# A change to a kernel

A Trainium2 kernel in raw Bass. Each change is traced through the code before it is run; then its result is given, and at the end why.

## The inputs

From the reference program:

~~~python
D_MODEL = 1024
BATCH = 1
SEQ = 1024
DEPTH = 1
DEC_BATCH = 8
DEC_SEQ = 4
PAST_LEN = 4096
PAGE_SIZE = 128
HEAD_DIM = 64
N_GROUPS = 3
HEADS_PER_GROUP = 4
N_HEADS = N_GROUPS * HEADS_PER_GROUP
D_ATT = N_HEADS * HEAD_DIM
D_ATT_OUT = HEADS_PER_GROUP * HEAD_DIM
WINDOWS = (128, 512, 2048)
DILATIONS = (1, 4, 16)
C_CONV = D_MODEL
CONV_WIDTH = 31
D_FF = -(-8 * D_MODEL // (3 * 256)) * 256
N_IN = 3 * D_ATT + 2 * C_CONV + 2 * D_MODEL
RMS_EPS = 1e-6
LN_EPS = 1e-5
NEG_INF = -1e30
ATT_SCALE = HEAD_DIM ** -0.5
kernel_name = "dilated_window_conformer_conv_gated_hybrid_step"
_drawn_inputs = setup_inputs
def setup_inputs(seed: int = 0) -> dict:
    key = jax.random.key(seed)
    ks = jax.random.split(key, 24)
    f32 = jnp.float32
    nrm = lambda k, shape, scale: jax.random.normal(k, shape, f32) * scale
    lens = [min(w, PAST_LEN) for w in WINDOWS]
    return {
        "x_prompt": nrm(ks[0], (BATCH, SEQ, D_MODEL), 1.0),
        "x_sample": nrm(ks[1], (DEC_BATCH, DEC_SEQ, D_MODEL), 1.0),
        "cache_kv_w128": nrm(ks[2], (DEPTH, DEC_BATCH, lens[0], 2, HEADS_PER_GROUP, HEAD_DIM), 1.0),
        "cache_kv_w512": nrm(ks[3], (DEPTH, DEC_BATCH, lens[1], 2, HEADS_PER_GROUP, HEAD_DIM), 1.0),
        "cache_kv_w2048": nrm(ks[4], (DEPTH, DEC_BATCH, lens[2], 2, HEADS_PER_GROUP, HEAD_DIM), 1.0),
        "state_conv": nrm(ks[5], (DEPTH, DEC_BATCH, CONV_WIDTH - 1, C_CONV), 0.5),
        "norm_mix_w": 1.0 + nrm(ks[6], (DEPTH, D_MODEL), 0.02),
        "w_in": nrm(ks[7], (DEPTH, D_MODEL, N_IN), D_MODEL ** -0.5),
        "q_norm_w": 1.0 + nrm(ks[8], (DEPTH, HEAD_DIM), 0.02),
        "k_norm_w": 1.0 + nrm(ks[9], (DEPTH, HEAD_DIM), 0.02),
        "w_att": nrm(ks[10], (DEPTH, D_ATT_OUT, D_MODEL), D_ATT_OUT ** -0.5),
        "conv_w": nrm(ks[11], (DEPTH, CONV_WIDTH, C_CONV), CONV_WIDTH ** -0.5),
        "conv_b": nrm(ks[12], (DEPTH, C_CONV), 0.02),
        "conv_ln_w": 1.0 + nrm(ks[13], (DEPTH, C_CONV), 0.02),
        "conv_ln_b": nrm(ks[14], (DEPTH, C_CONV), 0.02),
        "w_conv_out": nrm(ks[15], (DEPTH, C_CONV, D_MODEL), C_CONV ** -0.5),
        "w_out": nrm(ks[16], (DEPTH, D_MODEL, D_MODEL), D_MODEL ** -0.5),
        "norm_ffn_w": 1.0 + nrm(ks[17], (DEPTH, D_MODEL), 0.02),
        "w_gate_up": nrm(ks[18], (DEPTH, D_MODEL, 2 * D_FF), D_MODEL ** -0.5),
        "w_down": nrm(ks[19], (DEPTH, D_FF, D_MODEL), D_FF ** -0.5),
    }
def setup_inputs(seed=0):
    import zlib
    import numpy as np
    out = dict(_drawn_inputs(seed))
    spreads = {}
    factors = {'q_norm_w': 8.0,
     'k_norm_w': 3.685,
     'conv_b': 4.033,
     'conv_ln_w': 6.61,
     'conv_ln_b': 8.0,
     'norm_ffn_w': 4.034}
    for name, (base, spread) in spreads.items():
        noise = np.random.default_rng([zlib.crc32(name.encode()), seed]).standard_normal(out[name].shape)
        drawn = base * np.exp(spread * noise) if base else spread * noise
        out[name] = __import__('jax').numpy.asarray(drawn.astype(out[name].dtype))
    for name, factor in factors.items():
        out[name] = (out[name] * factor).astype(out[name].dtype)
    return out
~~~

## The kernel

This version passes the check below. Parts that the changes do not touch are left out, as marked.

~~~python
from contextlib import ExitStack
import concourse.bass as bass
from concourse import mybir
F32 = mybir.dt.float32
F32R = mybir.dt.float32r
ALU = mybir.AluOpType
ACT = mybir.ActivationFunctionType
AX_X = mybir.AxisListType.X
ds = bass.ds
P = 128
D = 1024
SEQ = 1024
DEC_B, DEC_S = 8, 4
NS = DEC_B * DEC_S
T = SEQ + NS
NCH = 3
CH = T // NCH
PC2 = SEQ - 2 * CH
KT = D // P
HD = 64
NG, NH = 3, 4
GW = NH * HD
# ... lines 23 to 25 left out
CW = 31
HIST = CW - 1
SEG = HIST + DEC_S
ULEN = HIST + SEQ + DEC_B * SEG
DFF = 2816
FT = DFF // P
SCALE = HD ** -0.5
# ... lines 33 to 40 left out
QKV0 = GLU0 + 2 * KT
GATE0 = QKV0 + 6 * NG
CO0 = GATE0 + 2 * KT
# ... lines 44 to 49 left out
DNG = 2 * NT
RING = 2 * NCH
NSLOT = NCH * (ATT0 - GATE0)
CO_SLOT = NCH * 2 * KT
# ... lines 54 to 68 stand in the diff
SW = 256 + 8
def build(nc, a):
    ctx = ExitStack()
    base = (nc.sbuf_base + 63) // 64 * 64
    cursor = [base]
    def at(name, shape, dt, offset):
        return nc.alloc_sbuf_tensor_at(name, shape, dt, offset=offset)
# ... lines 76 to 82 left out
    ident = perm("ident", [P, P])
# ... lines 84 to 98 left out
    REG = KT * T * 4
    S1, S2, S3, S4, S5 = (R0 + i * REG for i in range(5))
# ... lines 101 to 124 left out
    kc = [at(f"kc{i}", [P, DEC_S, GW], F32, B0 + i * DEC_S * GW * 4) for i in range(3)]
# ... lines 126 to 129 left out
    o3 = at("o3", [P, NG, KT, SW], F32, U0)
    pt = at("pt", [P, 2 * NH, P], F32, U0 + 6 * T * 4)
    rowt = at("rowt", [P, NG, 2, P], F32, U0 + 6 * T * 4)
    cur2 = [U0 + 6 * T * 4 + 2 * NH * P * 4]
    def reg(name, shape, dt=F32):
        n = 4
        for x in shape[1:]:
            n *= x
        t = at(name, shape, dt, cur2[0])
        cur2[0] += (n + 31) // 32 * 32
        return t
    sc = reg("sc", [P, NG, P])
    nmx = reg("nmx", [P, NH])
    sst = reg("sst", [P, 4])
    assert cur2[0] <= U0 + 6 * ULEN * 4
    ob2 = [reg(f"ob2{i}", [P, SW]) for i in range(3)]
    qb = [reg(f"qb{i}", [P, DEC_S, GW]) for i in range(2)]
    assert cur2[0] <= U0 + KT * ULEN * 4
    cw = [at(f"cw{i}", [P, KT, NH], F32, U0 + KT * ULEN * 4 - 2048 + i * 128) for i in range(8)]
    cur2 = [U0 + KT * ULEN * 4]
    srows = reg("srows", [P, 3, GW])
    pb = reg("pb", [P, NH, 2 * P])
    kvv = reg("kvv", [P, KT, GW])
    assert cur2[0] <= nc.sbuf_usable_end
# ... lines 154 to 162 stand in the diff
    ha = at("ha", [P, KT, T], F32, S2)
    hhi = at("hhi", [P, KT, T], F32R, S1)
    hlo = at("hlo", [P, KT, T], F32R, S2)
    sga = [at(f"sga{i}", [P, KT, CH], F32, o) for i, o in enumerate((S4 + 28160, S4))]
    othi = at("othi", [P, 2, T], F32R, S4 + KT * CH * 4)
    otlo = at("otlo", [P, 2, T], F32R, S4 + KT * CH * 4 + 2 * T * 4)
    assert KT * CH * 4 + 4 * T * 4 <= 28160 and 28160 + KT * CH * 4 <= S5 + 2 * T * 4 - S4
    WO = [S5 + 2 * T * 4, S4]
# ... lines 171 to 174 left out
    x1s = at("x1s", [NS, D], F32, WO[0] + 2 * KT * 512 * 4)
    assert WO[0] + 2 * KT * 512 * 4 + D * 4 <= nc.sbuf_usable_end
# ... lines 177 to 184 left out
    ps = ctx.enter_context(nc.psum_tensor("ps", [P, 8, 512], F32))
    def sem(name):
        return ctx.enter_context(nc.semaphore(name))
    s_const, s_wb, s_ident, s_mats, s_qkw = (sem(n) for n in ("s_const", "s_wb", "s_ident", "s_mats", "s_qkw"))
    s_ut, s_urow = sem("s_ut"), sem("s_urow")
    s_x = [sem(f"s_x{t}") for t in range(KT + 1)]
    s_ss, s_rs, s_xs, s_tr, s_ahi, s_alo = (sem(n) for n in ("s_ss", "s_rs", "s_xs", "s_tr", "s_ahi", "s_alo"))
    s_vt, s_vec, s_stt, s_stu, s_pad = (sem(n) for n in ("s_vt", "s_vec", "s_stt", "s_stu", "s_pad"))
    s_raw = [sem(f"s_raw{i}") for i in range(2)]
    s_hi, s_lo, s_pe = sem("s_hi"), sem("s_lo"), sem("s_pe")
    s_z = [sem(f"s_z{i}") for i in range(2)]
    s_zfd = [sem(f"s_zfd{i}") for i in range(2)]
    s_g, s_gfd, s_a, s_af = (sem(n) for n in ("s_g", "s_gfd", "s_a", "s_af"))
    s_ufree = sem("s_ufree")
    s_sig, s_conv = sem("s_sig"), sem("s_conv")
    s_sq, s_ssr, s_msr, s_sqrt = sem("s_sq"), sem("s_ssr"), sem("s_msr"), sem("s_sqrt")
    s_ztd, s_zta = sem("s_ztd"), sem("s_zta")
    s_zst = [sem(f"s_zst{i}") for i in range(2)]
    s_utail, s_pexp0 = sem("s_utail"), sem("s_pexp0")
    s_ln = {n: sem(f"ln_{n}") for n in ("mean", "cen", "sq", "var", "root", "norm", "act")}
    move_rows = []
    s_kvt, s_kva, s_kvd, s_srows = (sem(n) for n in ("s_kvt", "s_kva", "s_kvd", "s_srows"))
    s_vin = [sem(f"s_vin{g}") for g in range(NG)]
    s_qk = [sem(f"s_qk{g}") for g in range(NG)]
    s_kvo = [sem(f"s_kvo{g}") for g in range(NG)]
    s_S, s_max, s_P, s_PT, s_pta, s_ptd, s_O, s_Oe = (sem(n) for n in ("s_S", "s_max", "s_P", "s_PT", "s_pta", "s_ptd", "s_O", "s_Oe"))
    s_ost = [sem(f"s_ost{i}") for i in range(4)]
# ... lines 212 to 219 stand in the diff
    s_sga = [sem(f"s_sga{c}") for c in range(NCH)]
    s_ht, s_hhi, s_hlo = sem("s_ht"), sem("s_hhi"), sem("s_hlo")
    s_wo = [[sem(f"s_wo{h}{q}") for q in range(4)] for h in range(2)]
    s_woh, s_wol, s_nfw = sem("s_woh"), sem("s_wol"), sem("s_nfw")
    s_xo, s_xadd, s_rs2, s_n, s_nT, s_nhi, s_nlo = (sem(n) for n in ("s_xo", "s_xadd", "s_rs2", "s_n", "s_nT", "s_nhi", "s_nlo"))
    s_sil, s_gt, s_ahi2, s_alo2 = sem("s_sil"), sem("s_gt"), sem("s_ahi2"), sem("s_alo2")
    s_up, s_dn, s_add, s_yst = sem("s_up"), sem("s_dn"), sem("s_add"), sem("s_yst")
    s_out, s_cache = sem("s_out"), sem("s_cache")
# ... lines 228 to 235 left out
    def finished(eng, n):
# ... lines 237 to 245 left out
        elif n < ATT0:
            eng.wait_ge(s_g, NCH * (n - GATE0 + 1))
# ... lines 248 to 256 left out
    ATT_BLOCKS = [(g, b) for g in range(NG) for b in range(KT)]
    NB = len(ATT_BLOCKS)
# ... lines 259 to 262 left out
    MOVE_BASE = [sum(NMOVE[:g]) for g in range(NG + 1)]
    MOVES_ACT = [sum((NMOVE[x] + 1) // 2 for x in range(g)) for g in range(NG + 1)]
    MOVES_DVE = [sum(NMOVE[x] // 2 for x in range(g)) for g in range(NG + 1)]
    NKVO = [2 + DEC_B, 2 * 4 + DEC_B, 2 * 16 + DEC_B]
    def block_at(q, lag):
        for g in range(NG):
            if 0 <= q - lag - BLOCK_SLOT[g] < KT:
                return g * KT + q - lag - BLOCK_SLOT[g]
# ... lines 271 to 277 stand in the diff
    scr_z = a["scr_z"]
    def win_cols(c0):
        return w_in[:, ds(c0, P)].rearrange("(k p) f -> p k f", p=P)
    scr_q, scr_o = a["scr_q"], a["scr_o"]
    NOUT_C = 1 + DEC_B
    NCACHE = 2 * DEC_B + 4 * DEC_B + 1
# ... lines 284 to 305 left out
    def _(sp):
        def load(slot, src, wait_lo=None):
            if wait_lo is not None:
# ... lines 309 to 311 left out
        for t in range(KT):
            sp.dma_start(xtok[:, t, :], a["x_prompt"][0, t * P:(t + 1) * P, :]).then_inc(s_x[t], 16)
            if t == 0:
                sp.dma_start(wb[:, :], a["norm_mix_w"].partition_broadcast(P).rearrange("q a d -> q (a d)")).then_inc(s_wb, 16)
                sp.dma_start(ident[:, :], a["c_ident"]).then_inc(s_ident, 16)
# ... lines 317 to 319 left out
        sp.dma_start(xtok[0:NS, KT, :], a["x_sample"].rearrange("b s d -> (b s) d")).then_inc(s_x[KT], 16)
        sp.dma_start(vrow[0:CW, :], a["conv_w"][0]).then_inc(s_const, 16)
        for i, n in enumerate(("conv_b", "conv_ln_w", "conv_ln_b", "norm_ffn_w")):
            sp.dma_start(vrow[CW + i:CW + i + 1, :], a[n]).then_inc(s_const, 16)
# ... lines 324 to 330 left out
        with nc.allow_non_contiguous_dma(reason="128 weights"):
            for i, n in enumerate(("q_norm_w", "k_norm_w")):
                for h in range(2):
                    sp.dma_start(qkw[HD * h:HD * h + HD, i:i + 1], a[n].rearrange("a d -> d a")).then_inc(s_qkw, 16)
# ... lines 335 to 362 left out
        def tail_stores(x):
# ... lines 364 to 366 left out
            else:
                for b in range(DEC_B):
                    sp.dma_start(a["conv_sample"][0, b, HIST - DEC_S:HIST, :], urows[DEC_S * b:DEC_S * b + DEC_S, :]).then_inc(s_out, 16)
        def kv_stores(g):
            sp.wait_ge(s_kva, MOVES_ACT[g + 1])
            sp.wait_ge(s_kvd, MOVES_DVE[g + 1])
            sp.dma_start(scr_q[g].rearrange("k r d -> r k d"), srows[0:NS, :, :]).then_inc(s_srows, 16)
            for k, rows in enumerate((krows, kvv)):
# ... lines 375 to 380 left out
                else:
                    for r in range(16):
                        sp.dma_start(out[r:SEQ:16, :], rows[HD * (r % 2):HD * (r % 2) + HD, r // 2, :]).then_inc(s_kvo[g], 16)
            for b in range(DEC_B):
                sp.dma_start(a[f"kv_sample{g}"][0, b, WIN[g] - DEC_S:WIN[g]].rearrange("t k h d -> t (k h d)"),
                             srows[DEC_S * b:DEC_S * b + DEC_S, 1:3, :].rearrange("p k d -> p (k d)")).then_inc(s_kvo[g], 16)
        def block_store(n):
            g, b = ATT_BLOCKS[n]
            row = out_row(n)
            sp.wait_ge(s_Oe, n + 1)
            if g == 0:
                sp.dma_start(scr_o[0, b * P:b * P + P, :], row[:, :]).then_inc(s_ost[n % 4], 16)
            elif g == 1:
                r0 = b // 2 + 512 * (b % 2)
                sp.dma_start(scr_o[1, r0:r0 + 509:4, :], row[:, :]).then_inc(s_ost[n % 4], 16)
            else:
                for h in range(2):
                    sp.dma_start(scr_o[2, 2 * b + h:SEQ:16, :], row[HD * h:HD * h + HD, :]).then_inc(s_ost2[b % 3], 16)
        def partial_loads():
            sp.wait_ge(s_S, NB)
# ... lines 401 to 405 left out
            sp.dma_start(o3[:, :, :, :], scr_o.rearrange("x (t p) c -> p x t c", p=P)).then_inc(s_o12, 16)
        def row_loads():
            sp.wait_ge(s_PT, NB)
            sp.wait_ge(s_O, NB)
            sp.wait_ge(s_srows, 16 * NG)
            for g in range(NG):
                rows = scr_q[g].rearrange("k r (h d) -> k (r h) d", h=NH)
                for k in range(2):
                    sp.dma_start(rowqk[:, g, k, :], rows[k]).then_inc(s_row, 16)
                    sp.dma_start(rowv[:, g, k, :], rows[2]).then_inc(s_row, 16)
        def conv_gate_load(j):
            if j < 2:
                sp.wait_ge(s_zst[j % 2], 16 * (ATT0 - KT - QKV0) // 2)
# ... lines 419 to 429 left out
        def wo_load(h):
            for q in range(4):
                src = a["w_out"][0][q * 256:(q + 1) * 256, h * 512:(h + 1) * 512].rearrange("(k p) f -> p k f", p=P)
                sp.dma_start(woraw[h][:, 2 * q:2 * q + 2, :], src).then_inc(s_wo[h][q], 16)
# ... lines 434 to 453 left out
        for jj in range(ATT0 - GATE0):
            if 2 * KT < jj < 3 * KT - 1:
                conv_gate_load(jj - 2 * KT + 1)
            for q in range(NCH * jj, NCH * jj + NCH):
# ... lines 458 to 461 left out
                for g in range(NG):
                    if q == MOVE_SLOT[g] + 2:
                        kv_stores(g)
                    if g and q == BLOCK_SLOT[g - 1] + KT + 1:
                        attention_loads(g)
                n = block_at(q, 2)
                if n is not None:
                    block_store(n)
                if q % NCH == 1:
# ... lines 471 to 481 stand in the diff
                store(GATE0 + jj)
            if jj == 2 * KT - 1:
                conv_gate_load(0)
# ... lines 485 to 493 left out
        wo_load(1)
# ... lines 495 to 506 left out
    def _(pool):
# ... lines 508 to 517 left out
        for b in range(DEC_B):
            pool.wait_ge(s_lo, 4 * b + 3)
            cache_copy(1, b)
        def cache_tile(n, kind, g, b):
            c = a[caches[g]][0, b, :, kind].rearrange("t h d -> t (h d)")
            if n >= 3 and n - 3 < NB:
                pool.wait_ge(s_sc, n - 3 + 1)
            elif n >= 3:
                pool.wait_ge(s_kcf, n - 3 - NB + 1)
            if g == 0:
                pool.dma_start(kc[n % 3][:, DEC_S - 1, :], c).then_inc(s_kc[n % 3], 16)
            else:
                pool.dma_start(kc[n % 3][:, :, :], c.rearrange("(i r) d -> i r d", r=DIL[g])[:, 0:DEC_S, :]).then_inc(s_kc[n % 3], 16)
        pool.wait_ge(s_ln["norm"], NCH)
# ... lines 532 to 537 stand in the diff
                pool.wait_ge(s_prod, n - 1)
# ... lines 539 to 545 stand in the diff
                cache_copy(2, b, q, 4)
        pool.dma_start(a["conv_sample"][0, :, 0:HIST - DEC_S, :], a["state_conv"][0, :, DEC_S:HIST, :]).then_inc(s_cache, 16)
    NC0 = 5 + 2
    TURN_BANKS = (6, 7, 2, 5)
    @block.tensor
    def _(pe):
        def split_products(out, w, k, rhs_hi, rhs_lo, first, last):
# ... lines 553 to 556 left out
            return pe_mm(out, wl, rhs_hi, start=False, stop=last)
# ... lines 558 to 639 left out
        def dense(q):
# ... lines 641 to 644 left out
            if jj == 0:
                pe.wait_ge(s_zfd[0], NCH * (GATE0 // 2 - 1) + c + 1)
# ... lines 647 to 663 left out
        def move(g, i):
# ... lines 665 to 670 left out
            bank = 3 + i % 5
# ... lines 672 to 687 left out
        def moves(g, part):
            if part == 0:
                if g == 0:
                    pe.wait_ge(s_urow, 2)
                    pe.wait_ge(s_zfd[1], NCH * GATE0 // 2)
                elif g == 1:
                    pe.wait_ge(s_Oe, KT)
# ... lines 695 to 699 left out
        def scores(n):
            g, b = ATT_BLOCKS[n]
            if b == 0:
                pe.wait_ge(s_kva, MOVES_ACT[g + 1])
                pe.wait_ge(s_kvd, MOVES_DVE[g + 1])
            if n >= 1:
                pe.wait_ge(s_max, n)
            w = 2 * P if two_key_blocks(g, b) else P
            k0 = (b + 1) * P - w
            for h in range(NH):
                r = slice(HD * (h % 2), HD * (h % 2) + HD)
                mm = nc.tensor.matmul(ps[:, 3 + h % 2, (h // 2) * 256:(h // 2) * 256 + w], qk[r, h // 2, b * P:(b + 1) * P],
                                      qk[r, 2 + h // 2, k0:k0 + w], start=True, stop=True)
            mm.then_inc(s_S, 1)
# ... lines 714 to 725 left out
        def weighted_sums(n):
# ... lines 727 to 729 left out
            if n >= 1:
                pe.wait_ge(s_Oe, n)
            nk = 2 if two_key_blocks(g, b) else 1
            for h in range(NH):
                for x in range(nk):
                    mm = nc.tensor.matmul(ps[:, 7, h * HD:(h + 1) * HD], pt[:, x * NH + h, :],
                                          kvv[:, b + 1 - nk + x, h * HD:(h + 1) * HD], start=x == 0, stop=x == nk - 1)
            mm.then_inc(s_O, 1)
        def ln_mean(c):
            if c == 0:
                pe.wait_ge(s_conv, 1)
                pe.wait_ge(s_Oe, 2 * KT)
# ... lines 742 to 744 left out
        def ln_var(c):
            pe.wait_ge(s_ln["sq"], c + 1)
            if c == 2:
                pe.wait_ge(s_ln["root"], 1)
            for k in range(KT):
                mm = nc.tensor.matmul(ps[:, 6 + c % 2, 0:CH], allmean[:, :], lsq[:, k, :], start=k == 0, stop=k == KT - 1)
# ... lines 751 to 761 stand in the diff
                pe.wait_ge(s_sc, DEC_B * (g + 1))
                nc.tensor.transpose(ps[:, 5 + g, 0:P], sc[:, g, :], ident[:, :])
                nc.tensor.matmul(ps[:, 5 + g, P:2 * P], rowt[0:HD, g, 0, :], rowt[0:HD, g, 1, :], start=True, stop=True).then_inc(s_snew, 1)
        def row_probs():
            pe.wait_ge(s_pexp, 1)
            for g in range(NG):
                for x in range(2):
                    mm = nc.tensor.transpose(ps[:, 4 + g, x * P:(x + 1) * P], prow[:, g, x * P:(x + 1) * P], ident[:, :])
            mm.then_inc(s_ppT, 1)
# ... lines 771 to 777 stand in the diff
                w = NH if g else NH * DEC_S
                col = b * NH * DEC_S + s * NH
                for hp in range(2):
                    mm = nc.tensor.matmul(ps[:, 3, hp * P + col:hp * P + col + w], kc[m % 3][:, s if g else DEC_S - 1, hp * P:(hp + 1) * P],
                                          ptr[:, g, 0, col:col + w], start=n == 0 and hp == 0 and s == 0, stop=False, skip_group_check=True)
            mm.then_inc(s_kcf, 1)
        def new_values():
            for g in range(NG):
                for hp in range(2):
                    mm = nc.tensor.matmul(ps[:, 3, hp * P:(hp + 1) * P], rowv[:, g, :, :].rearrange("p a d -> p (a d)"), ptr[:, g, 1, :],
                                          start=False, stop=g == NG - 1, skip_group_check=True)
            mm.then_inc(s_pv, 1)
        def combined_turns():
            pe.wait_ge(s_comb, 1)
# ... lines 792 to 798 stand in the diff
            if q == CO_SLOT:
                first_conv_out()
            elif q >= CO_SLOT + NCH or q < CO_SLOT:
# ... lines 802 to 816 stand in the diff
            if 0 <= q - LN_SLOT < NCH:
# ... lines 818 to 833 stand in the diff
        def unit_free(r):
            if r < RING:
                if r < NCH:
# ... lines 837 to 882 left out
        def up(i, t, after=None):
# ... lines 884 to 928 left out
    def _(act):
        def split_hi(slot, n, z2, first=False):
# ... lines 931 to 935 left out
            nc.scalar.copy(whi[slot][:, :], raw[slot][:, :]).then_inc(s_hi, 1)
# ... lines 937 to 968 left out
        for g in range(NG):
            for i in range(6):
                m = QKV0 + 6 * g + i
                s = m % 2
                for c in range(NCH):
                    if 1 <= i <= 4:
                        q = 12 * g + NCH * (i - 1) + c
                        act.wait_ge(s_ssr, q + 1)
                        if i > 1:
                            act.wait_ge(s_ztd, NCH * (m - 2 - QKV0) + c + 1)
# ... lines 979 to 985 left out
        def split_at(n):
            act.wait_ge(s_raw[n % 2], 16 * (n // 2) + 16)
            finished(act, n - 2)
            act.copy(whi[n % 2][:, :], raw[n % 2][:, :]).then_inc(s_hi, 1)
        def tails_out(x):
            act.wait_ge(s_ut, x + 1)
            row = urow if x == 0 else urows
            n = HIST if x == 0 else NS
            act.copy(row[:, :].rearrange("p (a b) -> p a b", a=2), ps[0:n, 6:8, :]).then_inc(s_urow, 1)
        def gate(q):
# ... lines 996 to 998 left out
            act.wait_ge(s_zst[m % 2], 16 * ((m - QKV0) // 2))
            act.activation(zt[m % 2][:, cols(c)], z(0, c), ACT.Sigmoid).then_inc(s_zta, 1)
        def move_out(eng, g, i, sem_):
# ... lines 1002 to 1005 left out
            bank = 3 + i % 5
# ... lines 1007 to 1017 left out
            (eng.copy if eng is act else nc.vector.tensor_copy)(dst, src).then_inc(sem_, 1)
        move_rows.append(move_out)
        def exps(n):
# ... lines 1021 to 1023 left out
            row = out_row(n)
            for h in range(NH):
                last = act.activation(pb[:, h, 0:w], pb[:, h, 0:w], ACT.Exp, bias=nmx[:, h:h + 1], scale=SCALE,
                                      accum_out=row[:, GW + NH + h:GW + NH + h + 1])
            last.then_inc(s_P, 1)
        def probs_out(n):
# ... lines 1030 to 1033 left out
            if two_key_blocks(g, b):
                act.copy(pt[:, NH:2 * NH, :], ps[:, 6, :].rearrange("p (h q) -> p h q", h=NH)).then_inc(s_pta, 1)
            else:
                act.copy(pt[:, 2:NH, :], ps[:, 6, 0:2 * P].rearrange("p (h q) -> p h q", h=2)).then_inc(s_pta, 1)
        def outputs(n):
            act.wait_ge(s_O, n + 1)
            act.copy(out_row(n)[:, 0:GW], ps[:, 7, 0:GW]).then_inc(s_Oe, 1)
# ... lines 1041 to 1058 left out
        def conv_hi():
            act.wait_ge(s_g, CO_SLOT)
            act.drain()
            for k in range(KT):
                act.copy(shi[:, k, :], conv[:, k, :]).then_inc(s_shi, 1)
        def wo_hi(h, q):
            act.wait_ge(s_wo[h][q], 16)
            act.copy(wohi[h][:, 2 * q:2 * q + 2, :], woraw[h][:, 2 * q:2 * q + 2, :]).then_inc(s_woh, 1)
        def turned_out(x):
            act.wait_ge(s_oT, x + 1)
            act.copy(othi[:, x // 2, (x % 2) * 512:(x % 2) * 512 + 512], ps[:, 4 + x, :]).then_inc(s_oTh, 1)
        tails_out(0)
        for q in range(NSLOT):
            if q < CO_SLOT:
# ... lines 1073 to 1080 stand in the diff
            n = block_at(q, 1)
            if n is not None:
                probs_out(n)
# ... lines 1084 to 1089 stand in the diff
                        move_out(act, g, i, s_kva)
                if q == MOVE_SLOT[g] + 1:
                    for i in range(6, NMOVE[g], 2):
                        move_out(act, g, i, s_kva)
            if 1 <= q - LN_SLOT <= NCH:
                ln_root(q - LN_SLOT - 1)
            if 0 <= q - LN_SLOT < NCH:
                ln_square(q - LN_SLOT)
# ... lines 1098 to 1112 stand in the diff
                act.wait_ge(s_cd, 1)
                for g in range(NG):
                    last = act.activation(cw[g + 1][:, :, :], cw[g + 1][:, :, :], ACT.Exp, scale=SCALE)
                last.then_inc(s_cw, 1)
            if q == TURN_SLOT:
                act.wait_ge(s_pv, 1)
                for h in range(NH):
                    r = slice(HD * (h % 2), HD * (h % 2) + HD)
                    src = ps[r, 3, (h // 2) * P:(h // 2 + 1) * P].rearrange("p (x h) -> p x h", h=NH)[:, :, h]
                    last = act.copy(othi[r, h // 2, SEQ:T], src)
                last.then_inc(s_oTh, 1)
                for x in range(4):
                    turned_out(x)
            if 0 <= q - WO_SLOT < 4:
                wo_hi(0, q - WO_SLOT)
        split_at(ATT0 + 1)
        def att_hi(i):
            act.wait_ge(s_ht, i + 1)
            act.copy(hhi[:, i % KT, cols(i // KT)], sga[i // KT % 2][:, i % KT, :]).then_inc(s_hhi, 1)
# ... lines 1132 to 1143 left out
        def norm_hi(t):
            n = rows_of(t)
            for h in range(2):
                act.wait_ge(s_nT, 2 * t + h + 1)
                act.copy(nhi[:, 4 * h:4 * h + 4, t * P:t * P + n], ps[:, 6 + h, 0:4 * n].rearrange("p (k n) -> p k n", k=4)).then_inc(s_nhi, 1)
# ... lines 1149 to 1153 left out
        def ffn_up(i):
            n0 = up_job(i)
            for t in range(2):
# ... lines 1157 to 1162 left out
                for c in range(NCH):
                    act.wait_ge(s_gt, 2 * NCH * i + NCH * t + c + 1)
                    act.copy(achi[i % 2][:, t, cols(c)], sil[t][:, cols(c)]).then_inc(s_ahi2, 1)
# ... lines 1166 to 1172 left out
    def _(dve):
        V = nc.vector
# ... lines 1175 to 1181 left out
        def scale(t):
# ... lines 1183 to 1186 left out
            V.scalar_tensor_tensor(xtok[0:n, t, :], xtok[0:n, t, :], rs9[0:n, t:t + 1], wb[0:n, :], ALU.mult, ALU.mult).then_inc(s_xs, 1)
# ... lines 1188 to 1202 left out
        def conv_params():
            dve.wait_ge(s_vt, 1)
            V.tensor_copy(vec[:, :, :], ps[:, 6, 0:KT * NVEC].rearrange("p (k v) -> p k v", k=KT)).then_inc(s_vec, 1)
            for k in range(KT):
                dve.wait_ge(s_stt, k + 1)
                V.tensor_copy(u[:, k, HIST + SEQ:].rearrange("p (b r) -> p b r", b=DEC_B)[:, :, 0:HIST],
                              ps[:, 7 - k % 2, 0:DEC_B * HIST].rearrange("p (b r) -> p b r", b=DEC_B)).then_inc(s_stu, 1)
        def tap(k, tau):
# ... lines 1211 to 1214 left out
            return V.scalar_tensor_tensor(dst, src, w, dst, ALU.mult, ALU.add)
        for j in range(KT):
            split_lo(0, 2 * j + 2, j + 1)
            for c in range(NCH):
# ... lines 1219 to 1221 left out
                last = V.tensor_tensor(u[:, j, HIST + c * CH:HIST + c * CH + n], z(0, c)[:, 0:n], sg[:, c * CH:c * CH + n], ALU.mult)
                if c == 2:
                    last = V.tensor_tensor(u[:, j, HIST + SEQ:].rearrange("p (b r) -> p b r", b=DEC_B)[:, :, HIST:SEG],
                                           z(0, c)[:, n:CH].rearrange("p (b s) -> p b s", b=DEC_B),
                                           sg[:, SEQ:T].rearrange("p (b s) -> p b s", b=DEC_B), ALU.mult)
                last.then_inc(s_zfd[0], 1)
                dve.drain().then_inc(s_zfd[1], 1)
# ... lines 1229 to 1235 stand in the diff
                      u[:, :, HIST + SEQ:].rearrange("p k (b r) -> p k b r", b=DEC_B)[:, :, :, HIST:SEG]).then_inc(s_utail, 1)
        def sample_conv(j):
            us = u[:, j, HIST + SEQ:].rearrange("p (b r) -> p b r", b=DEC_B)
            win = bass.AP(us.tensor, us.offset, [us.ap[0], [SEG, DEC_B], [1, DEC_S], [1, CW]])
            wv = vec[:, j, 0:CW]
            wr = bass.AP(wv.tensor, wv.offset, [wv.ap[0], [0, DEC_B], [0, DEC_S], [1, CW]])
            dve.drain()
            V.tensor_tensor(sprod[:, :, :, :], win, wr, ALU.mult)
            dve.drain()
            V.tensor_reduce(conv[:, j, SEQ:T], sprod[:, :, :, :].rearrange("p b s w -> p (b s) w"), AX_X, ALU.add)
            dve.drain()
            return V.tensor_scalar(conv[:, j, SEQ:T], conv[:, j, SEQ:T], vec[:, j, V_B:V_B + 1], None, ALU.add)
        dve.wait_ge(s_qkw, 16 * 4)
        dve.wait_ge(s_mats, 16 * 5)
        def qkv_out(m, c):
# ... lines 1251 to 1253 left out
            if m - QKV0 >= 2:
                dve.wait_ge(s_zst[s], 16 * ((m - QKV0) // 2))
            dve.wait_ge(s_z[s], NCH * (m // 2) + c + 1)
            for (dst, src), (_, r) in zip(permuted(g, zt[s], z(s, c), c), permuted(g, zt[s], rsb[:, cols(c)], c)):
                if i < 4:
                    last = V.scalar_tensor_tensor(dst, src, qkw[:, i // 2:i // 2 + 1], r, ALU.mult, ALU.mult)
                else:
                    last = V.tensor_copy(dst, src)
            last.then_inc(s_ztd, 1)
            dve.drain().then_inc(s_zfd[s], 1)
        for g in range(NG):
            for i in range(6):
                m = QKV0 + 6 * g + i
# ... lines 1267 to 1276 stand in the diff
                split_lo(m % 2, m + 2, m // 2 + 1)
        for c in range(NCH):
            qkv_out(GATE0 - 1, c)
        def maxima(n):
            g, b = ATT_BLOCKS[n]
            dve.wait_ge(s_S, n + 1)
            if n >= 1:
                dve.wait_ge(s_PT, n)
            if n == 0:
                dve.wait_ge(s_out, 16 * NOUT_C)
            if 4 <= n < 2 * KT:
                dve.wait_ge(s_ost[n % 4], 16 * (n // 4))
            if n >= 2 * KT + 3:
                dve.wait_ge(s_ost2[b % 3], 32 * (b // 3))
            w = 2 * P if two_key_blocks(g, b) else P
            mask = (band[:, :] if w == 2 * P else band[:, P:2 * P]) if g < 2 else pair[:, :]
            row = out_row(n)
            for h in range(NH):
                V.tensor_tensor_reduce(pb[:, h, 0:w], ps[:, 3 + h % 2, (h // 2) * 256:(h // 2) * 256 + w], mask, 1.0, -3e38,
                                       ALU.add, ALU.max, row[:, GW + h:GW + h + 1])
            dve.drain()
            V.tensor_scalar(nmx[:, :], row[:, GW:GW + NH], -SCALE, None, ALU.mult).then_inc(s_max, 1)
        def probs_in(n):
            g, b = ATT_BLOCKS[n]
            dve.wait_ge(s_PT, n + 1)
            if n >= 1:
                dve.wait_ge(s_O, n)
            w = NH if two_key_blocks(g, b) else 2
            V.tensor_copy(pt[:, 0:w, :], ps[:, 5, 0:w * P].rearrange("p (h q) -> p h q", h=w)).then_inc(s_ptd, 1)
# ... lines 1306 to 1310 left out
        def ln_norm(c):
            dve.wait_ge(s_ln["root"], c + 1)
            V.tensor_tensor(conv[:, :, cols(c)], conv[:, :, cols(c)], over_rows(lrs[:, :]), ALU.mult).then_inc(s_ln["norm"], 1)
# ... lines 1314 to 1322 stand in the diff
            dve.wait_ge(s_snew, NG)
            V.tensor_tensor(prow[:, :, :], ps[:, 5:5 + NG, 0:2 * P], smask[:, :, :], ALU.add)
            dve.drain()
            V.tensor_reduce(sst[:, 0:1], prow[:, :, :].rearrange("p g k -> p (g k)"), AX_X, ALU.max)
            dve.drain()
            V.tensor_scalar(sst[:, 1:2], sst[:, 0:1], -SCALE, None, ALU.mult).then_inc(s_prow, 1)
        def row_norm():
# ... lines 1330 to 1332 left out
            V.tensor_scalar(prow[:, :, :], prow[:, :, :], sst[:, 3:4], None, ALU.mult).then_inc(s_pexp, 1)
        rows = [o3[:, x] for x in range(NG)]
        mx = [r[:, :, GW:GW + NH] for r in rows]
        def combine_max():
# ... lines 1337 to 1341 left out
            for g in range(NG):
                last = V.tensor_tensor(cw[g + 1][:, :, :], mx[g], cw[0][:, :, :], ALU.subtract)
            last.then_inc(s_cd, 1)
        def combine_weights():
# ... lines 1346 to 1349 left out
            V.tensor_tensor(cw[4][:, :, :], cw[4][:, :, :], cw[5][:, :, :], ALU.add)
            dve.drain()
            V.tensor_tensor(cw[4][:, :, :], cw[4][:, :, :], cw[6][:, :, :], ALU.add)
# ... lines 1353 to 1355 left out
            for g in range(NG):
                V.tensor_tensor(cw[g + 1][:, :, :], cw[g + 1][:, :, :], cw[7][:, :, :], ALU.mult)
            dve.drain()
        def combine_group(g):
            for h in range(NH):
                f = cw[g + 1][:, :, h:h + 1].to_broadcast([P, KT, HD])
                src = rows[g][:, :, h * HD:(h + 1) * HD]
# ... lines 1363 to 1370 stand in the diff
            for h in range(NH):
                r = slice(HD * (h % 2), HD * (h % 2) + HD)
                src = ps[r, 3, (h // 2) * P:(h // 2 + 1) * P].rearrange("p (x h) -> p x h", h=NH)[:, :, h]
# ... lines 1374 to 1379 stand in the diff
        def conv_gate(q):
            j, c = (q - CO_SLOT) // NCH, q % NCH
            dve.wait_ge(s_sgc[j % 2], 16 * (j // 2 + 1))
            dve.wait_ge(s_g, q + 1)
            V.tensor_tensor(ha[:, j, cols(c)], z(0, c), sgc[j % 2][:, cols(c)], ALU.mult).then_inc(s_gfd, 1)
# ... lines 1385 to 1387 left out
        def wo_lo(h, q):
            dve.wait_ge(s_woh, 4 * h + q + 1)
            V.tensor_tensor(wolo[h][:, 2 * q:2 * q + 2, :], woraw[h][:, 2 * q:2 * q + 2, :], wohi[h][:, 2 * q:2 * q + 2, :].bitcast(F32), ALU.subtract).then_inc(s_wol, 1)
# ... lines 1391 to 1405 stand in the diff
                        move_rows[0](dve, g, i, s_kvd)
# ... lines 1407 to 1413 stand in the diff
                if v == KT * CW - 1:
                    sample_conv(KT - 1).then_inc(s_conv, 1)
                    dve.drain()
            if 0 <= q - LN_SLOT < NCH:
# ... lines 1418 to 1433 stand in the diff
            if q == COMB_SLOT + 1:
                combine_weights()
# ... lines 1436 to 1442 stand in the diff
                    turned_lo(x)
                dve.drain().then_inc(s_oTl, 1)
            if 0 <= q - WO_SLOT < 4:
                wo_lo(0, q - WO_SLOT)
        split_lo(1, ATT0 + 1, 0)
        def att_gate(i):
# ... lines 1449 to 1454 left out
            V.tensor_tensor(g, ps[:, r % RING, 0:CH], g, ALU.mult).then_inc(s_af, 1)
            dve.drain()
            V.tensor_tensor(g, g, ha[:, j, cols(c)], ALU.add).then_inc(s_ht, 1)
# ... lines 1458 to 1461 left out
        def residual(half, t):
# ... lines 1463 to 1466 left out
            V.tensor_tensor(x1_half(t, half), x1_half(t, half), ps[0:n, UNITS.index(("out", o)) % RING, :], ALU.add).then_inc(s_xadd, 1)
        def norm_scale(t):
# ... lines 1469 to 1476 left out
            V.scalar_tensor_tensor(xn[t % 2][0:n, :], x1_tile(t), rs9[0:n, t:t + 1], nfw[0:n, :], ALU.mult, ALU.mult).then_inc(s_n, 1)
# ... lines 1478 to 1506 left out
        def ffn_up(i):
            n0 = up_job(i)
            for t in range(2):
                split_lo(0, n0 + 2 * t + 2, 0)
                for c in range(NCH):
# ... lines 1512 to 1514 left out
                    V.tensor_tensor(sil[t][:, cols(c)], z(1, c), sil[t][:, cols(c)], ALU.mult).then_inc(s_gt, 1)
# ... lines 1516 to 1518 left out
        def ffn_down(i, half):
            for t in range(NT):
                n, d = rows_of(t), NT * half + t
                dve.wait_ge(s_dn, DNG * i + d + 1)
                V.tensor_tensor(x1_half(t, half), x1_half(t, half), ps[0:n, d % RING, :], ALU.add).then_inc(s_add, 1)
# ... lines 1524 to 1574 left out
~~~

## The check

Each version is built for the chip and then run in the instruction-level simulator with its race detector on. The run must end, and the outputs must be finite and agree with the reference within bounds. A version can fail by a data race, a semaphore race, a deadlock, NaN or inf, wrong values, a read of memory that it has not written, or a refusal by the build. The simulator fills memory that was never written with NaN and refuses most reads of bytes that still belong to an earlier tile.

## Change 1, to the kernel above

~~~diff
--- before.py
+++ after.py
@@ -54,15 +54,17 @@
 MOVE_SLOT = (1, 13, 29)
 BLOCK_SLOT = (3, 15, 31)
 LN_SLOT = 25
-DEC_SLOT = 53
-PV_SLOT = 57
-COMB_SLOT = 57
-TURN_SLOT = 65
-WO_SLOT = 68
-KTILES = [1] * 10 + [1, 2, 1, 2, 1, 2, 1] + [0] + [1] * 4
-KTILE_SLOT = 31
-TAPS_GLU = 13
-TAPS_QKV = 5
+ROW_SLOT = 47
+PV_SLOT = 53
+COMB_SLOT = 52
+WO_LOAD = COMB_SLOT + 7
+WO_SLOT = 62
+TURN_SLOT = 69
+QB_TILES = 16
+KTILES = [1, 1, 1, 2, 1, 1, 2, 1, 1, 2, 1, 2] + [1, 2, 1, 1, 2, 1]
+KTILE_SLOT = 29
+TAPS_GLU = (6, 13, 13, 13, 13, 13, 13, 8)
+TAPS_QKV = (3, 5)
 TAPS_SLOT = 3
 V_B, V_LW, V_LB, V_NF = CW, CW + 1, CW + 2, CW + 3
 NVEC = CW + 4
@@ -154,9 +156,9 @@
     rowqk = at("rowqk", [P, NG, 2, HD], F32, U0 + KT * ULEN * 4 + 3 * GW * 4)
     cur2 = [cur2[0] - KT * GW * 4]
     prow = reg("prow", [P, NG, 2 * P])
-    ptr = reg("ptr", [P, NG, 2, P])
-    rowv = reg("rowv", [P, NG, 2, HD])
-    assert cur2[0] <= nc.sbuf_usable_end
+    ptr = at("ptr", [P, NG, 2, P], F32, S2 + (KT - 1) * T * 4)
+    rowv = at("rowv", [P, NG, 2, HD], F32, S5 + 2 * T * 4 + 2 * KT * 512 * 4)
+    assert cur2[0] <= S5 + 2 * T * 4 + 2 * KT * 512 * 4
     shi = at("shi", [P, KT, T], F32R, S1)
     slo = at("slo", [P, KT, T], F32R, S3)
     sgc = [at(f"sgc{i}", [P, T], F32, misc + i * T * 4) for i in range(2)]
@@ -212,8 +214,8 @@
     s_ost2 = [sem(f"s_ost2{i}") for i in range(3)]
     s_kc = [sem(f"s_kc{i}") for i in range(3)]
     s_qb = [sem(f"s_qb{i}") for i in range(2)]
-    s_prod, s_sc, s_row, s_rowT, s_rowt, s_snew, s_prow, s_pexp, s_ppT, s_ptr, s_pv, s_kcf = (
-        sem(n) for n in ("s_prod", "s_sc", "s_row", "s_rowT", "s_rowt", "s_snew", "s_prow", "s_pexp", "s_ppT", "s_ptr", "s_pv", "s_kcf"))
+    s_prod, s_sc, s_row, s_rowT, s_rowt, s_snew, s_prow, s_pexp, s_ppT, s_ptr, s_pv, s_kcf, s_qrow = (
+        sem(n) for n in ("s_prod", "s_sc", "s_row", "s_rowT", "s_rowt", "s_snew", "s_prow", "s_pexp", "s_ppT", "s_ptr", "s_pv", "s_kcf", "s_qrow"))
     s_o12, s_cd, s_cw, s_comb, s_oT, s_oTh, s_oTl = (sem(n) for n in ("s_o12", "s_cd", "s_cw", "s_comb", "s_oT", "s_oTh", "s_oTl"))
     s_shi, s_slo = sem("s_shi"), sem("s_slo")
     s_sgc = [sem(f"s_sgc{i}") for i in range(2)]
@@ -271,7 +273,17 @@
         return None
     def out_row(n):
         return ob[n % 4] if n < 2 * KT else ob2[(n - 2 * KT) % 3]
-    TAP0 = KT * TAPS_GLU + 6 * NG * TAPS_QKV
+    def ktiles_at(q):
+        if not 0 <= q - KTILE_SLOT < len(KTILES):
+            return range(0)
+        k0 = sum(KTILES[:q - KTILE_SLOT])
+        return range(k0, k0 + KTILES[q - KTILE_SLOT])
+    def vtiles_at(q):
+        x = q - PV_SLOT
+        if not 0 <= x < 2 * DEC_B:
+            return range(0)
+        return range(NG * (x // 2), NG * (x // 2) + 2) if x % 2 == 0 else range(NG * (x // 2) + 2, NG * (x // 2) + 3)
+    TAPQ = [sum(TAPS_GLU) + (TAPS_QKV[0] + (n - 1) * TAPS_QKV[1] if n else 0) for n in range(6 * NG + 1)]
     UNITS = [("att", c * KT + j) for c in range(2) for j in range(KT)] + [("out", 0), ("out", 1)]
     UNITS += [("att", 2 * KT + j) for j in range(KT)] + [("out", o) for o in range(2, DNG)]
     w_in = a["w_in"][0]
@@ -471,11 +483,13 @@
                     job_load(GATE0 + jj + 3)
                 if q == BLOCK_SLOT[2] + KT + 3:
                     partial_loads()
-                if q == BLOCK_SLOT[2] + KT + 4:
+                if q == BLOCK_SLOT[2] + KT + 3:
                     row_loads()
+                if q == WO_LOAD:
+                    sp.wait_ge(s_comb, 1)
+                    wo_load(0)
                 if q == TURN_SLOT + 1:
                     att_gate_load(0)
-                    wo_load(0)
                     sp.dma_start(nfw[:, :], a["norm_ffn_w"].partition_broadcast(P).rearrange("q a d -> q (a d)")).then_inc(s_nfw, 16)
                     sp.dma_start(x1s[:, :], a["x_sample"].rearrange("b s d -> (b s) d")).then_inc(s_x[KT], 16)
             if jj < 2 * KT:
@@ -532,6 +546,8 @@
         for n in range(NB):
             g, b = n // DEC_B, n % DEC_B
             cache_tile(n, 0, g, b)
+            if n >= QB_TILES:
+                continue
             if b == 0:
                 pool.wait_ge(s_srows, 16 * (g + 1))
             if n >= 2:
@@ -539,7 +555,7 @@
             pool.dma_start(qb[n % 2][:, :, :].rearrange("p s d -> p (s d)"),
                            scr_q[g, 0, DEC_S * b:DEC_S * b + DEC_S, :].rearrange("r d -> (r d)").partition_broadcast(P)).then_inc(s_qb[n % 2], 16)
         for n in range(NB):
-            cache_tile(NB + n, 1, n // DEC_B, n % DEC_B)
+            cache_tile(NB + n, 1, n % NG, n // NG)
         for b in range(DEC_B):
             for q in range(4):
                 pool.wait_ge(s_lo, FFN0 + 1 + (4 * b + q) * 2)
@@ -751,11 +767,22 @@
             mm.then_inc(s_ln["var"], 1)
         def row_turns():
             pe.wait_ge(s_row, 16 * 4 * NG)
-            pe.wait_ge(s_Oe, NB)
+            pe.wait_ge(s_prod, NB)
             for g in range(NG):
                 for k in range(2):
                     mm = nc.tensor.transpose(ps[0:HD, 3 + g, k * P:(k + 1) * P], rowqk[:, g, k, :], ident[:, :])
             mm.then_inc(s_rowT, 1)
+        def query_rows(n):
+            b, i = n % DEC_B, n - QB_TILES
+            if i < 2:
+                pe.wait_ge(s_Oe, NB)
+            else:
+                pe.wait_ge(s_prod, n - 1)
+            for s in range(DEC_S):
+                row = DEC_S * b + s
+                mm = nc.tensor.matmul(ps[:, 3 + 2 * (i % 2) + s // 2, (s % 2) * GW:(s % 2 + 1) * GW],
+                                      ident[0:NS, row:row + 1].to_broadcast([NS, P]), srows[0:NS, 0, :], start=True, stop=True)
+            mm.then_inc(s_qrow, 1)
         def new_scores():
             pe.wait_ge(s_rowt, 1)
             for g in range(NG):
@@ -771,7 +798,7 @@
         def cache_values(n):
             if n == 0:
                 pe.wait_ge(s_ptr, 1)
-            g, b = n // DEC_B, n % DEC_B
+            g, b = n % NG, n // NG
             m = NB + n
             pe.wait_ge(s_kc[m % 3], 16 * (m // 3 + 1))
             for s in range(DEC_S if g else 1):
@@ -792,7 +819,7 @@
             for hp in range(2):
                 for x in range(2):
                     for t in range(4):
-                        mm = nc.tensor.transpose(ps[:, 4 + 2 * hp + x, t * P:(t + 1) * P], o3[:, 2, 4 * x + t, hp * P:(hp + 1) * P], ident[:, :])
+                        mm = nc.tensor.transpose(ps[:, 4 + 2 * hp + x, t * P:(t + 1) * P], o3[:, 0, 4 * x + t, hp * P:(hp + 1) * P], ident[:, :])
                     mm.then_inc(s_oT, 1)
         tails(0)
         for q in range(NSLOT):
@@ -802,15 +829,15 @@
                 dense(q)
             if q == 0:
                 tails(1)
+            n = block_at(q, 0)
+            if n is not None:
+                scores(n)
             n = block_at(q, 2)
             if n is not None:
                 weighted_sums(n)
             n = block_at(q, 1)
             if n is not None:
                 turn_probs(n)
-            n = block_at(q, 0)
-            if n is not None:
-                scores(n)
             for g in range(NG):
                 if q in (MOVE_SLOT[g], MOVE_SLOT[g] + 1):
                     moves(g, q - MOVE_SLOT[g])
@@ -818,16 +845,18 @@
                 ln_mean(q - LN_SLOT)
             if 1 <= q - LN_SLOT <= NCH:
                 ln_var(q - LN_SLOT - 1)
-            if q == DEC_SLOT:
+            for n in ktiles_at(q):
+                if n >= QB_TILES:
+                    query_rows(n)
+            if q == ROW_SLOT:
                 row_turns()
-            if q == DEC_SLOT + 1:
+            if q == ROW_SLOT + 1:
                 new_scores()
-            if q == DEC_SLOT + 3:
+            if q == ROW_SLOT + 5:
                 row_probs()
-            if 0 <= q - PV_SLOT < DEC_B:
-                for x in range(NG):
-                    cache_values(NG * (q - PV_SLOT) + x)
-            if q == PV_SLOT + DEC_B - 1:
+            for n in vtiles_at(q):
+                cache_values(n)
+            if q == PV_SLOT + 2 * DEC_B - 1:
                 new_values()
             if q == TURN_SLOT:
                 combined_turns()
@@ -1073,8 +1102,6 @@
                 gate(q)
             if q == 0:
                 tails_out(1)
-            if q % NCH == 0 and q > 0:
-                split_at(GATE0 + q // NCH + 1)
             n = block_at(q, 2)
             if n is not None:
                 outputs(n)
@@ -1084,6 +1111,8 @@
             n = block_at(q, 0)
             if n is not None:
                 exps(n)
+            if q % NCH == 0 and q > 0:
+                split_at(GATE0 + q // NCH + 1)
             for g in range(NG):
                 if q == MOVE_SLOT[g]:
                     for i in range(0, 5, 2):
@@ -1098,15 +1127,15 @@
             if 0 <= q - BLOCK_SLOT[2] - KT - 2 < 4:
                 ln_act(2 * (q - BLOCK_SLOT[2] - KT - 2))
                 ln_act(2 * (q - BLOCK_SLOT[2] - KT - 2) + 1)
+            if q == ROW_SLOT:
+                act.wait_ge(s_rowT, 1)
+                act.copy(rowt[0:HD, :, :, :].rearrange("p g k r -> p g (k r)"), ps[0:HD, 3:6, 0:2 * P]).then_inc(s_rowt, 1)
             if q == CO_SLOT - 1:
                 conv_hi()
-            if q == DEC_SLOT:
-                act.wait_ge(s_rowT, 1)
-                act.copy(rowt[0:HD, :, :, :].rearrange("p g k r -> p g (k r)"), ps[0:HD, 3:6, 0:2 * P]).then_inc(s_rowt, 1)
-            if q == DEC_SLOT + 2:
+            if q == ROW_SLOT + 4:
                 act.wait_ge(s_prow, 1)
                 act.activation(prow[:, :, :], prow[:, :, :], ACT.Exp, bias=sst[:, 1:2], scale=SCALE, accum_out=sst[:, 2:3]).then_inc(s_pexp0, 1)
-            if q == DEC_SLOT + 3:
+            if q == ROW_SLOT + 5:
                 act.wait_ge(s_ppT, 1)
                 act.copy(ptr[:, :, :, :].rearrange("p g k r -> p g (k r)"), ps[:, 4:4 + NG, 0:2 * P]).then_inc(s_ptr, 1)
             if q == COMB_SLOT:
@@ -1229,7 +1258,7 @@
             split_lo(1, 2 * j + 3, j + 1)
             if j == 0:
                 conv_params()
-            for v in range(TAPS_GLU * j, TAPS_GLU * (j + 1)):
+            for v in range(sum(TAPS_GLU[:j]), sum(TAPS_GLU[:j + 1])):
                 tap(v // CW, v % CW)
         V.tensor_copy(ptail[:, :, :], u[:, :, SEQ:SEQ + HIST])
         V.tensor_copy(utail[:, :, :].rearrange("p k (b s) -> p k b s", b=DEC_B),
@@ -1267,10 +1296,10 @@
                 for c in range(NCH):
                     if m > QKV0:
                         qkv_out(m - 1, c)
-                    v0 = KT * TAPS_GLU + TAPS_QKV * (m - QKV0)
-                    for v in range(v0 + (0, 1, 3)[c], v0 + (1, 3, 5)[c]):
+                    v0, v1 = TAPQ[m - QKV0], TAPQ[m - QKV0 + 1]
+                    for v in range(v0 + (v1 - v0) * c // NCH, v0 + (v1 - v0) * (c + 1) // NCH):
                         tap(v // CW, v % CW)
-                if (m - QKV0) % NCH == 0:
+                if (m - QKV0) % NCH == 1:
                     last = sample_conv((m - QKV0) // NCH)
                     if (m - QKV0) // NCH == 4:
                         last.then_inc(s_ufree, 1)
@@ -1314,9 +1343,15 @@
         def key_products(n):
             g, b = n // DEC_B, n % DEC_B
             dve.wait_ge(s_kc[n % 3], 16 * (n // 3 + 1))
-            dve.wait_ge(s_qb[n % 2], 16 * (n // 2 + 1))
+            if n < QB_TILES:
+                dve.wait_ge(s_qb[n % 2], 16 * (n // 2 + 1))
+                query = qb[n % 2][:, :, :]
+            else:
+                dve.wait_ge(s_qrow, n - QB_TILES + 1)
+                bank = 3 + 2 * ((n - QB_TILES) % 2)
+                query = ps[:, bank:bank + 2, :].rearrange("p a (s d) -> p (a s) d", d=GW)
             keys = kc[n % 3][:, :, :] if g else kc[n % 3][:, DEC_S - 1:DEC_S, :].to_broadcast([P, DEC_S, GW])
-            V.tensor_tensor(kc[n % 3][:, :, :], keys, qb[n % 2][:, :, :], ALU.mult).then_inc(s_prod, 1)
+            V.tensor_tensor(kc[n % 3][:, :, :], keys, query, ALU.mult).then_inc(s_prod, 1)
             dve.drain()
             V.tensor_reduce(sc[:, g, b * 16:(b + 1) * 16], kc[n % 3][:, :, :].rearrange("p s (h d) -> p (s h) d", h=NH), AX_X, ALU.add).then_inc(s_sc, 1)
         def row_logits():
@@ -1363,8 +1398,8 @@
                 V.tensor_tensor(src, src, f, ALU.mult)
         def combine_add(g):
             dve.drain()
-            last = V.tensor_tensor(o3[:, 2, :, 0:GW], o3[:, 2, :, 0:GW], o3[:, g, :, 0:GW], ALU.add)
-            if g == 1:
+            last = V.tensor_tensor(o3[:, 0, :, 0:GW], o3[:, 0, :, 0:GW], o3[:, g, :, 0:GW], ALU.add)
+            if g == 2:
                 last.then_inc(s_comb, 1)
         def sample_lo():
             dve.wait_ge(s_oTh, 1)
@@ -1374,6 +1409,7 @@
                 last = V.tensor_tensor(otlo[r, h // 2, SEQ:T], src, othi[r, h // 2, SEQ:T].bitcast(F32), ALU.subtract)
             last.then_inc(s_oTl, 1)
         def turned_lo(x):
+            dve.wait_ge(s_oT, 4)
             dve.wait_ge(s_oTh, x + 2)
             cc = slice((x % 2) * 512, (x % 2) * 512 + 512)
             V.tensor_tensor(otlo[:, x // 2, cc], ps[:, 4 + x, :], othi[:, x // 2, cc].bitcast(F32), ALU.subtract).then_inc(s_oTl, 1)
@@ -1391,15 +1427,15 @@
         for q in range(NSLOT):
             if q >= CO_SLOT:
                 conv_gate(q)
+            n = block_at(q, 0)
+            if n is not None:
+                maxima(n)
+            n = block_at(q, 1)
+            if n is not None:
+                probs_in(n)
             if q % NCH == 0 and q > 0:
                 n = GATE0 + q // NCH + 1
                 split_lo(n % 2, n, 0)
-            n = block_at(q, 1)
-            if n is not None:
-                probs_in(n)
-            n = block_at(q, 0)
-            if n is not None:
-                maxima(n)
             for g in range(NG):
                 if q == MOVE_SLOT[g]:
                     for i in range(1, 5, 2):
@@ -1407,7 +1443,7 @@
                 if q == MOVE_SLOT[g] + 1:
                     for i in range(5, NMOVE[g], 2):
                         move_rows[0](dve, g, i, s_kvd)
-            for v in range(TAP0 + TAPS_SLOT * q, min(TAP0 + TAPS_SLOT * (q + 1), KT * CW)):
+            for v in range(TAPQ[-1] + TAPS_SLOT * q, min(TAPQ[-1] + TAPS_SLOT * (q + 1), KT * CW)):
                 tap(v // CW, v % CW)
                 if v == (KT - 1) * CW - 1:
                     sample_conv(KT - 2)
@@ -1418,16 +1454,14 @@
                 ln_center(q - LN_SLOT)
             if 1 <= q - LN_SLOT <= NCH:
                 ln_norm(q - LN_SLOT - 1)
-            if 0 <= q - KTILE_SLOT < len(KTILES):
-                k0 = sum(KTILES[:q - KTILE_SLOT])
-                for n in range(k0, k0 + KTILES[q - KTILE_SLOT]):
-                    key_products(n)
+            for n in ktiles_at(q):
+                key_products(n)
             if q == CO_SLOT - 1:
                 for k in range(KT):
                     conv_lo(k)
-            if q == DEC_SLOT + 1:
+            if q == ROW_SLOT + 3:
                 row_logits()
-            if q == DEC_SLOT + 2:
+            if q == ROW_SLOT + 4:
                 row_norm()
             if q == COMB_SLOT:
                 combine_max()
@@ -1436,7 +1470,7 @@
             if 0 <= q - COMB_SLOT - 2 < NG:
                 combine_group(q - COMB_SLOT - 2)
             if 0 <= q - COMB_SLOT - 5 < 2:
-                combine_add(q - COMB_SLOT - 5)
+                combine_add(q - COMB_SLOT - 4)
             if q == TURN_SLOT:
                 sample_lo()
                 for x in range(4):
~~~

### Trace

1. Diff in order:
- Slot constants: ROW_SLOT 47, PV_SLOT 53, COMB_SLOT 52, WO_LOAD 59, WO_SLOT 62, TURN_SLOT 69; KTILES starts at slot 29; tap counts become tuples.
- `ptr` moves to S2 row 7, `rowv` to the address of `x1s`; the closing assert now bounds `prow`.
- New semaphore `s_qrow`; helpers `ktiles_at`, `vtiles_at`, `TAPQ`.
- SP: `row_loads` at slot 42, `wo_load(0)` at slot 59 after `s_comb`.
- Pool: no `qb` load for n >= 16; value tiles ordered (n % 3, n // 3).
- PE: `row_turns` waits `s_prod`; new `query_rows` (banks 3-6); transposes read `o3[:, 0]`; `scores` goes first.
- ACT and DVE: splits after attention work, row steps moved, tap loops on TAPQ, `key_products` may read PSUM, sum accumulates in `o3[:, 0]`, `turned_lo` waits `s_oT` 4.

2. Taps. TAPS_GLU sums to 92; TAPQ[18] = 92+3+85 = 180. KT*CW is 248, so 68 taps remain at 3 a slot; tap 247 falls in slot 22, before LN_SLOT 25. Does `s_ufree` still follow rows 0-4? `sample_conv(4)` now runs at m-QKV0 = 13, after TAPQ[14] = 160 taps, and 160 >= 155. Row 5 ends at tap 185, slot 1; `pt` and `nmx` above it are first written from slot 3 on. Closed.

3. Attention order. At slot q, PE runs scores(n), weighted_sums(n-2), turn_probs(n-1). scores(n) waits `s_max` n, from the previous slot. DVE's maxima(n) waits `s_PT` n, given by turn_probs(n-1) in this PE slot, which needs exps(n-1) and probs_in(n-2) from earlier slots among printed waits. The later split prepares the next unit, which PE does not need in this slot. No cycle shows.

4. Key tiles. KTILES sums to 16+8 = 24: tiles 0-15 in slots 29-40, tiles 16-23 in slots 41-46. Pool starts after `s_ln["norm"]` 3, given at slot 28. `query_rows(16)` waits `s_Oe` 24 (slot 40), so banks 3-6 are past their attention readers. Its out is [128, 256] from a [32, 128] stationary broadcast of one `ident` column and `srows[0:NS, 0, :]`, replicating row 4b+s; group 2's rows are in place because scores of g = 2 waited for every move. For i >= 2, `s_prod` >= n-1 says tile n-2 left the bank pair. DVE has one PSUM input, which the Trainium skill's PSUM page permits. Last tile 23 uses banks 5-6. `row_turns` then waits `s_prod` 24. Sound.

5. Value tiles. Slots 53-68 alternate two tiles and one: 8*3 = 24, and both Pool and PE use g = n % 3, b = n // 3. The first matmul alone has start=True in bank 3; new_values in slot 68 closes the group. `ptr` is written at slot 52 and read to slot 68; DVE writes `ha[:, 7]` from slot 69 after `s_g` 70, and PE matmuls complete in program order per the TensorE page. `rowv` against the `x1s` load at slot 70 depends on SP waits that are left out.

6. `row_norm` at 51 precedes `row_probs` at 52. Combining runs from slot 52; group adds are g = 1 at slot 57 and g = 2 at slot 58, which raises `s_comb`. `wo_load(0)` waits for it. The accumulator must survive past slot 59, now as `o3[:, 0]`.

7. What lies over `o3[:, 0]` at TURN_SLOT? Let X = U0 - S4. In bytes from S4, `o3` group x occupies X + 8448x to X + 8448(x+1). `othi` is 11264-19712 and `otlo` 19712-28160. Their sample columns SEQ:T are `othi` 15360-15488 and 19584-19712, `otlo` 23808-23936 and 28032-28160.
U0's line is left out, but printed lines bound it. `shi` S1, `ha` S2 and `slo` S3 are written from slots 47-48 while `o3` (loaded at 42) is live, so U0 does not fall inside S1-S3; U0 is at S4 or later, unless the whole block lies below R0. That alternative would put at least 42432 bytes under R0 and `x1s` ends at R0+180480: 222912 bytes against about 208 KiB (212992) usable. So X >= 0.

8. The earlier kernel passed with transposes reading `o3[:, 2]`, X+16896 to X+25344, and `sample_lo` unguarded against them. That needs X+16896 >= 28160, so X >= 11264. The new assert gives U0+42432+3072+4096+3072 <= S4+75008, so X <= 22336.

9. For X from 11264 to about 15392, `o3[:, 0]` covers 15360-15488: ACT's sample copy `last = act.copy(othi[r, h // 2, SEQ:T], src)` lands in it after only `act.wait_ge(s_pv, 1)`. For X from 15392 to 22336, X+8448 exceeds 23808 and X is below 23936: DVE's `sample_lo` writes `otlo[r, h // 2, SEQ:T]` inside it. The 32 unread bytes per 1056-byte tile cannot hide 128 bytes.

10. Does anything order those writes after the transposes? `combined_turns` waits only `s_comb` before its loop, then 16 transposes follow dense(69). `sample_lo` opens with `dve.wait_ge(s_oTh, 1)`, met by ACT's sample copy, which waits `s_pv` from slot 68. DVE's conv_gate(69) waits `s_g` 70, raised by dense(69) before the transposes. The new `dve.wait_ge(s_oT, 4)` sits in `turned_lo`, after `sample_lo` has already written. Nothing orders PE's reads against that write; the architecture page says engines are independent unless a semaphore joins them.

11. Weighing: step 10 is an unordered SBUF write/read for every X the printed bounds permit, whatever the timing. The left-out SP waits of step 5 are a lesser doubt. Step 4's new reads hold. The forecast is a data race between the sample-column write and the transposes of `o3[:, 0]`, with corrupted values possible behind it.

Verdict before the run: it fails with a data race (chance of passing: 17 in 100).

### Result

The version failed with a data race.

~~~text
RaceCondition: Single-core race (core 0)
WRITE(otlo_133) without proper synchronization with prior op READ(o3_97) which is PE instruction #5003, but this WRITE is only synchronized with PE instructions through #4992.
Prior Instruction I-4773 :  PE Matmult out=[dt.float32@ps_set+3328:[[4096, 128], [1, 128]]] in=[dt.float32@ident_49_set:[[128, 128], [1, 128]], dt.float32@o3_97_set+656:[[6336, 128], [1, 128]]] start_tensor_calc=True stop_tensor_calc=True is_transpose=True tile_size=(128, 128) tile_position=(0, 0) 
Current Instruction I-13714 : DVE TensorTensor wait:S[s_oTh]>=1 out=[dt.float32r@otlo_133_set+1024:[[2112, 64], [1, 32]]] in=[dt.float32@ps_set+1536:[[4096, 64], [4, 32]], dt.float32@othi_132_set+1024:[[2112, 64], [1, 32]]] op=AluOpType.subtract 
~~~

## Trying a fix

Step 10 found it: I-13714, `sample_lo`, writes `otlo` unordered against PE #5003 reading `o3` +656; DVE knows PE only through #4992. `s_oT` 4 must precede that write. The addresses put `o3[:, 0]` under `sga[0]` too, so slot 70's load needs it as well.

~~~diff
--- before.py
+++ after.py
@@ -490,4 +490,5 @@
                     wo_load(0)
                 if q == TURN_SLOT + 1:
+                    sp.wait_ge(s_oT, 4)
                     att_gate_load(0)
                     sp.dma_start(nfw[:, :], a["norm_ffn_w"].partition_broadcast(P).rearrange("q a d -> q (a d)")).then_inc(s_nfw, 16)
@@ -1403,4 +1404,5 @@
                 last.then_inc(s_comb, 1)
         def sample_lo():
+            dve.wait_ge(s_oT, 4)
             dve.wait_ge(s_oTh, 1)
             for h in range(NH):
@@ -1410,5 +1412,4 @@
             last.then_inc(s_oTl, 1)
         def turned_lo(x):
-            dve.wait_ge(s_oT, 4)
             dve.wait_ge(s_oTh, x + 2)
             cc = slice((x % 2) * 512, (x % 2) * 512 + 512)
~~~

All 16 transposes now finish before the first `otlo` write; `turned_lo` follows in DVE order. `combined_turns` waits only for `s_comb`, so the earlier wait closes no cycle. On SP the count also covers the `rowv` reads of slot 68 before `x1s` lands there. The remaining risk is a later reuse whose waits are left out, hidden so far because the run stopped at slot 69. Chance of passing: 77 in 100.

The patched version passed the check.

The run confirms that `s_oT` 4 at the head of `sample_lo` cures the race; the patched version was not run on a chip. The hunk on SP adds more than the message called for. "so slot 70's load needs it as well" is a guess at left-out lines: the overlap with `sga[0]` is real, but `att_gate_load` may already wait.

## Why change 1 failed

The rule comes from the architecture page of the Trainium skill and the code: engines run in parallel unless a semaphore joins them, and on its own engine a guard wait orders only what is issued after it.

Before the change the accumulator was `o3[:, 2]`, 16896 bytes higher and past the end of `otlo`, so the address protected `sample_lo`.

On a chip DVE could overwrite attention sums before PE reads them (not run).

The trace in hindsight. Step 10 decided it, naming the write, the transposes and the misplaced wait; steps 7 to 9 supplied the overlap. The message narrows X: bytes 2624 to 3136 of group 0 meet 23808 to 23936, so X lies between 20672 and 21312. That is step 9's second branch; the ACT write of its first branch does not overlap. Step 8 inferred X >= 11264 from the earlier pass, and the message agrees. Step 5's doubt about the `x1s` load rested on left-out SP waits. The patched version puts `s_oT` 4 before that load, which orders it after the `rowv` reads, so its pass does not show whether the left-out waits were enough.

To carry over. When an accumulator moves to another slice of an overlaid buffer, list every later write that the new slice overlaps, and check that each is ordered after the reads of the slice. Where a guard wait gives that order, it must precede the first of those writes on its engine, not just a later helper.
